# A change to a kernel

A Trainium2 kernel in raw Bass for eight cores. Each change is traced through the code before it is run; then its result is given, and at the end why.

## The reference

~~~python
import jax, jax.numpy as jnp
from jax import lax
import numpy as np
D_MODEL = 2048
BATCH = 16
SEQ = 2048
DEPTH = 1
HEAD_DIM = 128
ATTN_PATTERNS = ((128, 1), (512, 4), (2048, 16))
N_GROUPS = len(ATTN_PATTERNS)
HEADS_PER_GROUP = 4
ATTN_QKV = N_GROUPS * HEADS_PER_GROUP * HEAD_DIM
ATTN_OUT = HEADS_PER_GROUP * HEAD_DIM
BLK = 128
CONV_WIDTH = 1024
CONV_K = 3
MEM_LEN = 256
MEM_HEADS = 4
MEM_HEAD_DIM = 256
MEM_W = MEM_HEADS * MEM_HEAD_DIM
N_BRANCH = 3
EPS = 1e-6
SPLIT_SIZES = (ATTN_QKV, ATTN_QKV, ATTN_QKV, ATTN_OUT,
               CONV_WIDTH, CONV_WIDTH, CONV_WIDTH, CONV_WIDTH,
               MEM_W, MEM_W, N_BRANCH * D_MODEL)
IN_COLS = int(sum(SPLIT_SIZES))
SPLIT_IDX = [int(i) for i in np.cumsum(SPLIT_SIZES)[:-1]]
kernel_name = "hybrid_dilated_attn_shortconv_memory_gated_merge"
def rms_norm(t, g):
    tf = t.astype(jnp.float32)
    y = tf * lax.rsqrt(jnp.mean(tf * tf, axis=-1, keepdims=True) + EPS) * g.astype(jnp.float32)
    return y.astype(t.dtype)
def banded_causal_attn(q, k, v, span):
    N, L, H, E = q.shape
    nb = -(-L // BLK)
    pad = nb * BLK - L
    q = jnp.pad(q, ((0, 0), (0, pad), (0, 0), (0, 0)))
    k = jnp.pad(k, ((0, 0), (BLK, pad), (0, 0), (0, 0)))
    v = jnp.pad(v, ((0, 0), (BLK, pad), (0, 0), (0, 0)))
    qb = q.reshape(N, nb, BLK, H, E)
    def two_blocks(t):
        t = t.reshape(N, nb + 1, BLK, H, E)
        return jnp.concatenate([t[:, :-1], t[:, 1:]], axis=2)
    kb, vb = two_blocks(k), two_blocks(v)
    s = jnp.einsum('nbqhe,nbkhe->nbhqk', qb.astype(jnp.float32), kb.astype(jnp.float32)) * (E ** -0.5)
    qpos = jnp.arange(BLK)[:, None] + BLK
    kpos = jnp.arange(2 * BLK)[None, :]
    rel = qpos - kpos
    band = (rel >= 0) & (rel <= span)
    valid = (jnp.arange(nb)[:, None] * BLK + kpos - BLK) >= 0
    mask = band[None] & valid[:, None, :]
    s = jnp.where(mask[None, :, None], s, -jnp.inf)
    m = jnp.max(s, axis=-1, keepdims=True)
    p = jnp.exp(s - m)
    den = jnp.sum(p, axis=-1, keepdims=True)
    o = jnp.einsum('nbhqk,nbkhe->nbqhe', p / den, vb.astype(jnp.float32))
    lse = (m + jnp.log(den))[..., 0]
    o = o.reshape(N, nb * BLK, H, E)[:, :L]
    lse = lse.transpose(0, 1, 3, 2).reshape(N, nb * BLK, H)[:, :L]
    return o, lse
def dilated_causal_attn(q, k, v, window, dilation):
    B, S, H, E = q.shape
    L = S // dilation
    def to_classes(t):
        return t.reshape(B, L, dilation, H, E).transpose(0, 2, 1, 3, 4).reshape(B * dilation, L, H, E)
    o, lse = banded_causal_attn(to_classes(q), to_classes(k), to_classes(v), window // dilation)
    o = o.reshape(B, dilation, L, H, E).transpose(0, 2, 1, 3, 4).reshape(B, S, H, E)
    lse = lse.reshape(B, dilation, L, H).transpose(0, 2, 1, 3).reshape(B, S, H)
    return o, lse
def setup_inputs(seed: int = 0) -> dict:
    key = jax.random.key(seed)
    ks = jax.random.split(key, 16)
    f32 = jnp.float32
    def w(k, shape, fan_in):
        return jax.random.normal(k, shape, f32) * (fan_in ** -0.5)
    def gain(k, shape):
        return 1.0 + 0.02 * jax.random.normal(k, shape, f32)
    return {
        "x": jax.random.normal(ks[0], (BATCH, SEQ, D_MODEL), f32),
        "mem": jax.random.normal(ks[1], (BATCH, MEM_LEN, D_MODEL), f32),
        "norm_g": gain(ks[2], (D_MODEL,)),
        "mem_norm_g": gain(ks[3], (D_MODEL,)),
        "w_in": w(ks[4], (D_MODEL, IN_COLS), D_MODEL),
        "attn_q_norm": gain(ks[5], (N_GROUPS, HEAD_DIM)),
        "attn_k_norm": gain(ks[6], (N_GROUPS, HEAD_DIM)),
        "conv_w": w(ks[7], (CONV_K, CONV_WIDTH), CONV_K),
        "mem_w_kv": w(ks[8], (D_MODEL, 2 * MEM_W), D_MODEL),
        "mem_q_norm": gain(ks[9], (MEM_HEAD_DIM,)),
        "mem_k_norm": gain(ks[10], (MEM_HEAD_DIM,)),
        "w_br_attn": w(ks[11], (ATTN_OUT, D_MODEL), ATTN_OUT),
        "w_br_conv": w(ks[12], (CONV_WIDTH, D_MODEL), CONV_WIDTH),
        "w_br_mem": w(ks[13], (MEM_W, D_MODEL), MEM_W),
        "w_out": w(ks[14], (D_MODEL, D_MODEL), D_MODEL),
    }
def reference(x, mem, norm_g, mem_norm_g, w_in, attn_q_norm, attn_k_norm, conv_w,
              mem_w_kv, mem_q_norm, mem_k_norm, w_br_attn, w_br_conv, w_br_mem, w_out):
    B, S, D = x.shape
    for _layer in range(DEPTH):
        h = rms_norm(x, norm_g)
        proj = jnp.einsum('bsd,dc->bsc', h, w_in)
        (q, k, v, z_attn, conv_b, conv_c, conv_v, z_conv,
         mem_q, z_mem, gates) = jnp.split(proj, SPLIT_IDX, axis=-1)
        q = q.reshape(B, S, N_GROUPS, HEADS_PER_GROUP, HEAD_DIM)
        k = k.reshape(B, S, N_GROUPS, HEADS_PER_GROUP, HEAD_DIM)
        v = v.reshape(B, S, N_GROUPS, HEADS_PER_GROUP, HEAD_DIM)
        outs, lses = [], []
        for g, (window, dilation) in enumerate(ATTN_PATTERNS):
            qg = rms_norm(q[:, :, g], attn_q_norm[g])
            kg = rms_norm(k[:, :, g], attn_k_norm[g])
            o, lse = dilated_causal_attn(qg, kg, v[:, :, g], window, dilation)
            outs.append(o)
            lses.append(lse)
        alpha = jax.nn.softmax(jnp.stack(lses, axis=0), axis=0)
        a = jnp.sum(alpha[..., None] * jnp.stack(outs, axis=0), axis=0)
        a = a.reshape(B, S, ATTN_OUT).astype(x.dtype) * jax.nn.silu(z_attn)
        u = conv_c * conv_v
        y = sum(conv_w[j] * jnp.pad(u, ((0, 0), (j, 0), (0, 0)))[:, :S] for j in range(CONV_K))
        c = conv_b * y * jax.nn.silu(z_conv)
        mh = rms_norm(mem, mem_norm_g)
        mkv = jnp.einsum('bmd,dc->bmc', mh, mem_w_kv)
        mk, mv = jnp.split(mkv, 2, axis=-1)
        M = mem.shape[1]
        mq = rms_norm(mem_q.reshape(B, S, MEM_HEADS, MEM_HEAD_DIM), mem_q_norm)
        mk = rms_norm(mk.reshape(B, M, MEM_HEADS, MEM_HEAD_DIM), mem_k_norm)
        mv = mv.reshape(B, M, MEM_HEADS, MEM_HEAD_DIM)
        ms = jnp.einsum('bshe,bmhe->bhsm', mq.astype(jnp.float32), mk.astype(jnp.float32)) * (MEM_HEAD_DIM ** -0.5)
        mp = jax.nn.softmax(ms, axis=-1)
        mo = jnp.einsum('bhsm,bmhe->bshe', mp, mv.astype(jnp.float32))
        mo = mo.reshape(B, S, MEM_W).astype(x.dtype) * jax.nn.silu(z_mem)
        gt = jax.nn.sigmoid(gates.astype(jnp.float32).reshape(B, S, N_BRANCH, D)).astype(x.dtype)
        merged = (gt[:, :, 0] * jnp.einsum('bsc,cd->bsd', a, w_br_attn)
                  + gt[:, :, 1] * jnp.einsum('bsc,cd->bsd', c, w_br_conv)
                  + gt[:, :, 2] * jnp.einsum('bsc,cd->bsd', mo, w_br_mem))
        x = x + jnp.einsum('bsd,de->bse', merged, w_out)
    return x
~~~

## The kernel

This version passes the check below. Parts that the changes do not touch are left out, as marked.

~~~python
import contextlib
import numpy as np
import ml_dtypes
import concourse.bass as bass
import concourse.mybir as mybir
from concourse.bass_utils import run_bass_kernel_spmd
F32 = mybir.dt.float32
BF16 = mybir.dt.bfloat16
AF = mybir.ActivationFunctionType
ALU = mybir.AluOpType
S = 2048
D = 2048
NKC = 16
INC = 17408
EPS = 1e-6
NW = 6
DEPTH = NW - 1
C_Q, C_K, C_V, C_ZA = 0, 1536, 3072, 4608
C_CB, C_CC, C_CV, C_CZ = 5120, 6144, 7168, 8192
C_MQ, C_MZ, C_G = 9216, 10240, 11264
DIL = (1, 4, 16)
class _Op:
    __slots__ = ("eng", "fn", "reads", "writes", "is_dma", "token", "pre", "deps", "need_sig", "idx")
class _Chan:
    def __init__(self, sems):
        self.sems = sems
        self.n = 0
def _parts(keys):
    out = []
    for k in keys:
        if isinstance(k, tuple) and k[0] == "bo" and len(k) == 2:
            out.extend(("bo", k[1], c) for c in range(4))
        else:
            out.append(k)
    return tuple(out)
class Prog:
    ENGS = ("pe", "act", "dve", "pool", "sp")
    def __init__(self, dry):
        self.dry = dry
        self.ops = []
    def op(self, eng, fn, reads=(), writes=()):
        if self.dry:
            return
        o = _Op()
        o.eng, o.fn, o.reads, o.writes, o.is_dma = eng, fn, _parts(reads), _parts(writes), False
        o.token = None
        o.pre = None
        self.ops.append(o)
    def dma(self, eng, fn, chan, reads=(), writes=()):
        if self.dry:
            return
        o = _Op()
        o.eng, o.fn, o.reads, o.writes, o.is_dma = eng, fn, _parts(reads), _parts(writes), True
        n = chan.n
        chan.n += 1
        R = len(chan.sems)
        o.token = (chan.sems[n % R], 16 * (n // R + 1))
        o.pre = (chan.sems[n % R], 16 * (n // R)) if n >= R else None
        self.ops.append(o)
    def analyze(self, eng_sems, epoch=4096):
# ... lines 61 to 100 left out
        for o in self.ops:
            if o.need_sig and not o.is_dma:
                n = cnt[o.eng]
                cnt[o.eng] += 1
                sems = eng_sems[o.eng]
                assert n // epoch < len(sems), "not enough engine semaphores"
                o.token = (sems[n // epoch], n % epoch + 1)
        return cnt
    def emit(self, eng_name, eng):
        waited = {}
        for o in self.ops:
            if o.eng != eng_name:
                continue
            toks = [self.ops[d].token for d in o.deps]
            if o.pre is not None:
                toks.append(o.pre)
            for sem, val in toks:
# ... lines 118 to 126 left out
def build(nseq=2, debug=False):
    nc = bass.Bass("TRN2", target_bir_lowering=False)
    def din(name, shape, dt=F32):
        return nc.dram_tensor(name, list(shape), dt, kind="ExternalInput").ap()
# ... lines 131 to 149 left out
    y = nc.dram_tensor("y", [nseq, S, D], F32, kind="ExternalOutput").ap()
    dbg = None
    if debug:
        dbg = nc.dram_tensor("dbg", [128, 36 * 2048], BF16, kind="ExternalOutput").ap()
    def dscr(name, nblk, nk):
        return nc.dram_tensor(name, [nblk, 128, nk, 128], BF16, kind="Internal").ap()
    ws = {
# ... lines 157 to 161 left out
        "out": nc.dram_tensor("ws_out", [16, 128, 4, 512], BF16, kind="Internal").ap(),
    }
    mts = nc.dram_tensor("mts", [4, 128, 16, 512], BF16, kind="Internal").ap()
# ... lines 165 to 174 left out
    with es:
        def sb(name, shape, dt):
            return es.enter_context(nc.sbuf_tensor(name, list(shape), dt))
        hT = sb("hT", [128, 16, 2048], BF16)
        bo = sb("bo", [128, 20, 2048], BF16)
        Db = sb("Db", [128, 4, 2048], BF16)
        wp = sb("wp", [128, NW, 2048], BF16)
        tmp = sb("tmp", [128, 7, 512], F32)
        ub = sb("ub", [128, 2, 514], F32)
# ... lines 184 to 191 left out
        gmq = sb("gmq", [128, 2], F32)
        gmk = sb("gmk", [128, 2], F32)
        cw = sb("cw", [128, 3, 8], F32)
        sml = sb("sml", [128, 16], F32)
        psb = [es.enter_context(nc.psum_tensor("ps%d" % i, [128, 512], F32)) for i in range(8)]
        def sem(name):
            return es.enter_context(nc.semaphore(name))
        eng_sems = {e: [sem("s_%s_%d" % (e, i)) for i in range(6)] for e in ("pe", "act", "dve", "pool")}
        eng_sems["sp"] = []
        ch_w = _Chan([sem("c_w%d" % i) for i in range(NW)])
        ch_cv = _Chan([sem("c_cv%d" % i) for i in range(8)])
        ch_x = _Chan([sem("c_x%d" % i) for i in range(4)])
        ch_st = _Chan([sem("c_st%d" % i) for i in range(4)])
        ch_n = _Chan([sem("c_n%d" % i) for i in range(4)])
        ch_m = _Chan([sem("c_m%d" % i) for i in range(4)])
        ch_c = _Chan([sem("c_c%d" % i) for i in range(4)])
        def emit_all(P, plan):
            ps_idle = list(range(8))
            def ps_alloc():
                assert ps_idle, "all psum banks live"
                return ps_idle.pop(0)
            def ps_free(i):
                assert i not in ps_idle
                ps_idle.append(i)
            def PSB(i):
                return ("ps", i)
            def T(i):
                return tmp[:, i, :]
            def TB(i):
                return tmp[:, i, :].bitcast(BF16)
            def TK(i):
                return ("tmp", i)
            def BO(j, c=None):
                return ("bo", j) if c is None else ("bo", j, c)
            def mm(out, lhsT, rhs, start, stop, reads, writes):
                P.op("pe", lambda e: e.matmul(out, lhsT, rhs, start=start, stop=stop, skip_group_check=True),
                     reads, writes)
            def act(out, in_, func, reads, writes, scale=None, bias=None, accum_out=None):
                kw = {}
                if scale is not None:
                    kw["scale"] = scale
                if bias is not None:
                    kw["bias"] = bias
                if accum_out is not None:
                    kw["accum_out"] = accum_out
                P.op("act", lambda e: e.activation(out=out, in_=in_, func=func, **kw), reads, writes)
            def tt(eng, out, in0, in1, op, reads, writes):
                P.op(eng, lambda e: e.tensor_tensor(out=out, in0=in0, in1=in1, op=op), reads, writes)
            def stt(out, in0, scalar, in1, op0, op1, reads, writes):
                P.op("dve", lambda e: e.scalar_tensor_tensor(out=out, in0=in0, scalar=scalar, in1=in1,
                                                             op0=op0, op1=op1), reads, writes)
            def ts(eng, out, in0, scalar1, op0, reads, writes):
                P.op(eng, lambda e: e.tensor_scalar(out=out, in0=in0, scalar1=scalar1, scalar2=None, op0=op0),
                     reads, writes)
            def cp(eng, out, in_, reads, writes):
                if eng == "act":
                    P.op("act", lambda e: e.activation(out=out, in_=in_, func=AF.Copy), reads, writes)
                else:
                    P.op(eng, lambda e: e.tensor_copy(out=out, in_=in_), reads, writes)
            wst = {"req": [], "issued": 0, "consumed": 0, "conv": 0, "cap": NW, "gate": []}
            CONV_AHEAD = 32
            def w_convert_upto(n):
                paced = wst["cap"] + 3 * max(0, wst["consumed"] - NW) // 2
                while wst["conv"] < min(len(plan), n, paced):
                    for (name, j) in plan[wst["conv"]]:
                        convert(name, j, wst["gate"])
                    wst["conv"] += 1
            def w_issue(n):
                desc = plan[n]
                slot = n % NW
                off = 0
                for (name, j) in desc:
                    nk = wnk[name]
                    dst = wp[:, slot, off * 128:(off + nk) * 128]
                    src = ws[name][j].rearrange("p k c -> p (k c)")
                    P.dma("sp", lambda e, dst=dst, src=src: e.dma_start(out=dst, in_=src), ch_w,
                          reads=[("ws", name, j)], writes=[("w", slot)])
                    off += nk
            def w_prefetch(limit):
                w_convert_upto(limit + CONV_AHEAD - NW)
                while wst["issued"] < min(len(plan), limit):
                    w_issue(wst["issued"])
                    wst["issued"] += 1
            def wget_group(descs, hold=0):
                descs = [tuple(d) for d in descs]
                if P.dry:
                    wst["req"].extend(descs)
                    return [(None, None)] * len(descs)
                n0 = wst["consumed"]
                assert len(descs) <= NW
                for i, d in enumerate(descs):
                    assert plan[n0 + i] == d, (n0 + i, plan[n0 + i], d)
                w_convert_upto(n0 + CONV_AHEAD)
                while wst["issued"] < min(len(plan), n0 + NW - hold):
                    w_issue(wst["issued"])
                    wst["issued"] += 1
                wst["consumed"] += len(descs)
                out = []
                for i in range(len(descs)):
                    slot = (n0 + i) % NW
                    out.append((wp[:, slot, :].rearrange("p (k c) -> p k c", c=128), ("w", slot)))
                return out
            def wget(*desc):
                return wget_group([desc])[0]
            conv_done = set()
            def convert(name, j, gate):
                if (name, j) in conv_done:
                    return
                conv_done.add((name, j))
                dst = ws[name][j]
                src = wsrc[name][j // 4, j % 4] if name == "out" else wsrc[name][j]
                P.dma("pool", lambda e: e.dma_start(out=dst, in_=src), ch_cv, reads=gate, writes=[("ws", name, j)])
            def cdma(dst, src, key):
                P.dma("sp", lambda e: e.dma_start(out=dst, in_=src, allow_slow_non_contiguous=True), ch_c, writes=[key])
            def constants():
                with nc.allow_non_contiguous_dma(reason="tiny const loads"):
                    cdma(gq[:], attn_q_norm.rearrange("g e -> e g"), "gq")
                    cdma(gk[:], attn_k_norm.rearrange("g e -> e g"), "gk")
                    cdma(m01[:], c_m01, "m01")
                    cdma(m2[:], c_m2, "m2")
                    cdma(m0[:], c_m0, "m0")
                    cdma(cw[:], conv_w.rearrange("j (c p) -> p j c", p=128), "cw")
                    cdma(gmq[:], mem_q_norm.rearrange("(e p) -> p e", p=128), "gmq")
                    cdma(gmk[:], mem_k_norm.rearrange("(e p) -> p e", p=128), "gmk")
            if not P.dry:
                cdma(ident[:], c_ident, "ident")
                P.op("dve", lambda e: e.memset(ones[:], 1.0), writes=["ones"])
            def norm_transpose(tiles, xslots, eng, first):
                xs = [bo[:, k:k + 2, :].rearrange("p a b -> p (a b)").bitcast(F32) for k in xslots]
                xk = [[BO(k), BO(k + 1)] for k in xslots]
                order = [i % len(xs) for i in range(len(tiles))]
                if not first:
                    xs.append(Db[:, 2:4, :].rearrange("p a b -> p (a b)").bitcast(F32))
                    xk.append([("mT", k) for k in range(8, 16)])
                    order = [i % 3 for i in range(15)] + [0, 1, 0]
                slot_of = dict(enumerate(order))
                if first:
                    gb, gbk = bo[:, 8:10, :].rearrange("p a b -> p (a b)").bitcast(F32), [BO(8), BO(9)]
                else:
                    gb, gbk = tmp[:, 0:4, :].rearrange("p a b -> p (a b)"), [TK(k) for k in range(4)]
                hb = [Db[:, 0, :], Db[:, 1, :]]
                hbk = [[("mT", k) for k in range(4)], [("mT", k) for k in range(4, 8)]]
                nt = len(tiles)
                chan = ch_n if eng == "pool" else ch_x
                def load(i):
                    src = tiles[i][0]
                    P.dma(eng, lambda e, s3=slot_of[i], src=src: e.dma_start(out=xs[s3], in_=src), chan, writes=xk[slot_of[i]])
                def gain(i):
                    gvec = tiles[i][1]
                    if i == 0 or tiles[i - 1][1] is not gvec:
                        P.dma(eng, lambda e: e.dma_start(out=gb, in_=gvec.partition_broadcast(128)), chan, writes=gbk)
                def stats(i):
                    s3, s = slot_of[i], i % 2
                    ssq = sml[:, s:s + 1]
                    lnv = sml[:, 2 + s:3 + s]
                    rstd = sml[:, 4 + s:5 + s]
                    act(hb[s], xs[s3], AF.Square, xk[s3], hbk[s] + [("ssq", s)], accum_out=ssq)
                    act(lnv, ssq, AF.Ln, [("ssq", s)], [("lnv", s)], scale=1.0 / D, bias=EPS)
                    act(rstd, lnv, AF.Exp, [("lnv", s)], [("rstd", s)], scale=-0.5)
                def scaled(i):
                    s3, s = slot_of[i], i % 2
                    rstd = sml[:, 4 + s:5 + s]
                    stt(hb[s], xs[s3], rstd, gb, ALU.mult, ALU.mult, xk[s3] + gbk + [("rstd", s)], hbk[s])
                def turned(i):
                    s = i % 2
                    dstT, col, dst_keys = tiles[i][2:5]
                    for half in range(2):
                        b_ = ps_alloc()
                        pv = psb[b_][:].bitcast(BF16)
                        for q in range(8):
                            kc = half * 8 + q
                            o_ = pv[:, q * 128:(q + 1) * 128]
                            i_ = hb[s][:, kc * 128:(kc + 1) * 128]
                            P.op("pe", lambda e, o_=o_, i_=i_: e.transpose(o_, i_, ident[:]),
                                 hbk[s] + ["ident"], [PSB(b_)])
                        dst = dstT[:, half * 8:(half + 1) * 8, col:col + 128]
                        srcp = pv.rearrange("p (q t) -> p q t", t=128)
                        cp("act" if half == 0 else "dve", dst, srcp, [], [PSB(b_)] + dst_keys[half])
                        ps_free(b_)
                gain(0)
                for i in range(len(xs)):
                    load(i)
                yield
                for i in range(nt + 1):
                    if i >= 1:
                        turned(i - 1)
                    if first:
                        yield
                    if i < nt:
                        if i:
                            gain(i)
                        stats(i)
                        scaled(i)
                        for k in range(i + 1, nt):
                            if order[k] == order[i]:
                                load(k)
                                break
                    yield
            def HT(*cs):
                return [("hT", half, c) for half in range(2) for c in cs]
            def proj_fm(wv, wk, c):
                b_ = ps_alloc()
                for kc in range(NKC):
                    mm(psb[b_][:], wv[:, kc, :], hT[:, kc, c * 512:(c + 1) * 512], kc == 0, kc == NKC - 1,
                       [wk] + HT(c), [PSB(b_)])
                return b_
            def rms_a(banks, t_sq):
                sqv = TB(t_sq)
                for i, b_ in enumerate(banks):
                    act(sqv[:, i * 512:(i + 1) * 512], psb[b_][:], AF.Square, [], [PSB(b_), TK(t_sq)])
            def rms_b1(banks, t_sq):
                sqv = TB(t_sq)
                n = len(banks)
                sb_ = ps_alloc()
                for i in range(n):
                    mm(psb[sb_][:], ones[:], sqv[:, i * 512:(i + 1) * 512], i == 0, i == n - 1,
                       ["ones", TK(t_sq)], [PSB(sb_)])
                return sb_
            def rms_b2(banks, sb_, gains, outs, out_keys, ndim, t_r, view=None):
                view = view or (lambda a: a)
                act(T(t_r), psb[sb_][:], AF.Ln, [], [PSB(sb_), TK(t_r)], scale=1.0 / ndim, bias=EPS)
                ps_free(sb_)
                act(T(t_r), T(t_r), AF.Exp, [], [TK(t_r)], scale=-0.5)
                for i, b_ in enumerate(banks):
                    stt(outs[i], view(psb[b_][:]), gains[i], view(T(t_r)), ALU.mult, ALU.mult,
                        [TK(t_r)] + gains_keys, [PSB(b_)] + out_keys[i])
                    ps_free(b_)
            pend = []
            def flush_pending():
                todo = pend[:]
                del pend[:]
                for f in todo:
                    f()
            rr = {"n": 0}
            def qk_chunk(wv, wk, c, gain, dst, out_key):
                out, view = dst
                b_ = proj_fm(wv, wk, c)
                flush_pending()
                k = rr["n"] % 2
                rr["n"] += 1
                t_sq, t_r = (0, 1) if k == 0 else (5, 4)
                rms_a([b_], t_sq)
                def fin():
                    sb_ = rms_b1([b_], t_sq)
                    rms_b2([b_], sb_, [gain], [out], [out_key], 128, t_r, view)
                pend.append(fin)
            gains_keys = ["gq", "gk", "gmq", "gmk"]
            def silu_exp(zb, t):
                act(T(t), psb[zb][:], AF.Exp, [], [PSB(zb), TK(t)], scale=-1.0)
                act(T(t), T(t), AF.Ln, [], [TK(t)], bias=1.0)
                act(T(t), T(t), AF.Exp, [], [TK(t)], scale=-1.0)
            ykeys = []
            MK = [("mT", k) for k in range(4)]
            MV = [("mT", k) for k in range(4, 8)]
            def memrows(si):
                if si == 0:
                    return bo[:, 10:12, :].rearrange("p a b -> p (a b)").rearrange("p (k t) -> p k t", t=256), [BO(10), BO(11)]
                return (Db[:, 2:4, :].rearrange("p a b -> p (a b)").rearrange("p (k t) -> p k t", t=256),
                        [("mT", k) for k in range(8, 16)])
            def norms(si, xslots, eng):
                mhT, MH = memrows(si)
                tiles = [(x[si, i * 128:(i + 1) * 128, :], norm_g, hT, i * 128, [[("hT", 0, i // 4)], [("hT", 1, i // 4)]])
                         for i in range(16)]
                tiles += [(mem[si, i * 128:(i + 1) * 128, :], mem_norm_g, mhT, i * 128, [MH, MH]) for i in range(2)]
                return norm_transpose(tiles, xslots, eng, si == 0)
            for si in range(nseq):
# ... lines 458 to 508 left out
                def convw(j):
                    return wget_group([[("in", (cb_ + j * 128) // 128)] for cb_ in (C_CZ, C_CB, C_CC, C_CV)])
                def conv_block(j, wts):
                    (wZ, kZ), (wB, kB), (wC, kC), (wV, kV) = wts
                    for c in range(4):
# ... lines 514 to 520 left out
                        ps_free(bZ)
                        yield
                        bB = proj_fm(wB, kB, c)
                        tt("dve", T(3), psb[bB][:], T(3), ALU.mult, [], [PSB(bB), TK(3)])
                        ps_free(bB)
                        yield
                        bC = proj_fm(wC, kC, c)
                        cp("act", u[:, 2:514], psb[bC][:], [], [PSB(bC), uk])
                        ps_free(bC)
                        yield
                        bV = proj_fm(wV, kV, c)
                        tt("dve", u[:, 2:514], psb[bV][:], u[:, 2:514], ALU.mult, [], [PSB(bV), uk])
# ... lines 533 to 538 left out
                        tt("pool", bo[:, 4 + j, c * 512:(c + 1) * 512], T(2), T(3), ALU.mult, [TK(2), TK(3)],
                           [BO(4 + j)])
                        yield
                sqt, mqt = Db[:, 2, 0:1024], Db[:, 2, 1024:2048]
                pts = [Db[:, 3, 0:1024], Db[:, 3, 1024:2048]]
                MSQ, MMQ = [("mT", 8), ("mT", 9)], [("mT", 10), ("mT", 11)]
                MP = [[("mT", 12), ("mT", 13)], [("mT", 14), ("mT", 15)]]
                def mem_q(u):
                    qb = []
                    for e in range(2):
                        qb.append(proj_fm(u["wq"][e][0], u["wq"][e][1], u["c"]))
                        act(sqt[:, e * 512:(e + 1) * 512], psb[qb[e]][:], AF.Square, [], [PSB(qb[e])] + MSQ)
                    u["qb"] = qb
                def mem_rms(u):
                    sb_ = ps_alloc()
                    for e in range(2):
                        mm(psb[sb_][:], ones[:], sqt[:, e * 512:(e + 1) * 512], e == 0, e == 1, ["ones"] + MSQ,
                           [PSB(sb_)])
                    rms_b2(u["qb"], sb_, [gmq[:, 0:1], gmq[:, 1:2]], [mqt[:, 0:512], mqt[:, 512:1024]],
                           [MMQ, MMQ], 256, 0)
                def mem_scores(u):
                    mh = u["mh"]
                    pk, pT = MP[u["n"] % 2], pts[u["n"] % 2]
                    stb = [ps_alloc(), ps_alloc()]
                    for mt in range(2):
                        for e in range(2):
                            mm(psb[stb[mt]][:], mkT[:, mh * 2 + e, mt * 128:(mt + 1) * 128],
                               mqt[:, e * 512:(e + 1) * 512], e == 0, e == 1, MK + MMQ, [PSB(stb[mt])])
                    for mt in range(2):
                        act(pT[:, mt * 512:(mt + 1) * 512], psb[stb[mt]][:], AF.Exp, [], [PSB(stb[mt])] + pk,
                            scale=256 ** -0.5)
                        ps_free(stb[mt])
# ... lines 571 to 580 left out
                            mm(psb[mob[e]][:], mv[:, mt, mh * 256 + e * 128:mh * 256 + (e + 1) * 128],
                               pT[:, mt * 512:(mt + 1) * 512], mt == 0, mt == 1, MV + pk, [PSB(mob[e])])
                    act(T(1), psb[dnb][:], AF.Ln, [], [PSB(dnb), TK(1)])
                    ps_free(dnb)
                    u["mob"] = mob
                def mem_z(u):
                    u["zb"] = []
                    for e in range(2):
                        zb = proj_fm(u["wz"][e][0], u["wz"][e][1], u["c"])
                        u["zb"].append(zb)
                        act(T(2 + e), psb[zb][:], AF.Exp, [], [PSB(zb), TK(2 + e)], scale=-1.0)
                        act(T(2 + e), T(2 + e), AF.Ln, [], [TK(2 + e)], bias=1.0)
                def mem_gate(u):
                    mh, c = u["mh"], u["c"]
                    cs = slice(c * 512, (c + 1) * 512)
                    for e in range(2):
                        t = 2 + e
                        tt("dve", T(t), T(t), T(1), ALU.add, [TK(1)], [TK(t)])
                        act(T(t), T(t), AF.Exp, [], [TK(t)], scale=-1.0)
                    for e in range(2):
                        t, zb, mb = 2 + e, u["zb"][e], u["mob"][e]
                        tt("dve", T(t), psb[zb][:], T(t), ALU.mult, [], [PSB(zb), TK(t)])
                        ps_free(zb)
                        tt("dve", bo[:, 12 + mh * 2 + e, cs], psb[mb][:], T(t), ALU.mult, [TK(t)],
                           [PSB(mb), BO(12 + mh * 2 + e)])
                        ps_free(mb)
                def mem_wq(mh, hold):
                    return wget_group([[("in", (C_MQ + mh * 256 + e * 128) // 128)] for e in range(2)], hold=hold)
                MEMSTEPS = (((mem_keys, 0), (mem_keys, 1)), ((mem_keys, 2), (mem_keys, 3), (mem_vals, 0)),
                            ((mem_vals, 1),))
                def qk_dst(g, which, row, c):
                    if g == 0:
                        if which:
                            return row[:, c * 512:(c + 1) * 512], None
                        v = row[:, c * 512:(c + 1) * 512].rearrange("p (r i) -> p i r", r=4)
                        return v, lambda a: a.rearrange("p (i r) -> p i r", r=4)
                    d = DIL[g]
                    v = row.rearrange("p (r i) -> p i r", r=d)[:, c * 512 // d:(c + 1) * 512 // d, :]
                    return v, lambda a: a.rearrange("p (i r) -> p i r", r=d)
                for h in range(4):
                    if si == 0 and h:
                        for f_, k_ in MEMSTEPS[h - 1]:
                            f_(k_)
                    qT = [bo[:, 12 + g, :] for g in range(3)]
                    kT = [bo[:, 15 + g, :] for g in range(3)]
                    Vt = [v_.rearrange("p (j e) -> p j e", e=128) for v_ in (bo[:, 18, :], bo[:, 19, :], Db[:, 2, :])]
                    VK = [[BO(18)], [BO(19)], [("mT", k_) for k_ in range(8, 12)]]
                    szc = Db[:, 3, :]
                    ZK = [("mT", k_) for k_ in range(12, 16)]
                    if si == 0 and h == 0:
                        wqk = wget_group([[("in", (cb_ + g * 512) // 128)] for g in range(3) for cb_ in (C_Q, C_K)],
                                         hold=NW)
                        if not P.dry:
                            nrm = norms(0, (0, 2, 4, 6), "sp")
                            next(nrm)
                            constants()
                            for i in range(4):
                                next(nrm)
                                next(nrm)
                                w_prefetch(i + 1)
                            next(nrm)
                            for c in range(4):
                                wst["gate"] = [("hT", 1, c)]
                                wst["cap"] = NW + 1 + 3 * c
                                w_convert_upto(CONV_AHEAD)
                                for i, (wv, wk) in enumerate(wqk):
                                    g, which = i // 2, i % 2
                                    qk_chunk(wv, wk, c, (gq, gk)[which][:, g:g + 1],
                                             qk_dst(g, which, (qT, kT)[which][g], c),
                                             [BO((12, 15)[which] + g)])
                                    if c == 0:
                                        w_prefetch(min(NW, i + 5))
                                    if c == 3:
                                        w_prefetch(NW + i + 1)
                                    if 0 < i < 5:
                                        next(nrm, None)
                                    if i < 4:
                                        next(nrm, None)
                    for g in range(3):
                        for which, cbase, dst, gn, gkey in ((0, C_Q, qT[g], gq, "gq"), (1, C_K, kT[g], gk, "gk")):
                            if si == 0 and h == 0:
                                continue
                            wv, wk = wget(("in", (cbase + g * 512 + h * 128) // 128))
                            if P.dry:
                                continue
                            for c in range(4):
                                qk_chunk(wv, wk, c, gn[:, g:g + 1], qk_dst(g, which, dst, c),
                                         [BO((12 if which == 0 else 15) + g)])
                        wv, wk = wget(("in", (C_V + g * 512 + h * 128) // 128))
                        if P.dry:
                            continue
                        d = DIL[g]
                        nbg_ = 16 // d
                        for jg in range(4):
                            b_ = ps_alloc()
                            for jj in range(4):
                                j = jg * 4 + jj
                                r, blk = j // nbg_, j % nbg_
                                st = blk * 128 * d + r
                                for kc in range(NKC):
                                    mm(psb[b_][:, jj * 128:(jj + 1) * 128], hT[:, kc, st:st + 127 * d + 1:d],
                                       wv[:, kc, :], jj == 0 and kc == 0, jj == 3 and kc == NKC - 1,
                                       [wk] + HT(*((jg,) if d == 1 else (jj,) if d == 4 else range(4))), [PSB(b_)])
                            flush_pending()
                            cp("act" if jg % 2 == 0 else "dve", Vt[g][:, jg * 4:(jg + 1) * 4, :],
                               psb[b_][:].rearrange("p (j e) -> p j e", e=128), [], [PSB(b_)] + VK[g])
                            ps_free(b_)
                    wv, wk = wget(("in", (C_ZA + h * 128) // 128))
                    if P.dry:
                        convw(2 * h)
                        convw(2 * h + 1)
                        if h == 3:
                            mem_wq(0, 4)
                        continue
                    for c in range(4):
                        b_ = proj_fm(wv, wk, c)
                        flush_pending()
                        silu_exp(b_, 2 + c % 2)
                        tt("dve", szc[:, c * 512:(c + 1) * 512], psb[b_][:], T(2 + c % 2), ALU.mult, [TK(2 + c % 2)],
                           [PSB(b_)] + ZK)
                        ps_free(b_)
                    P2 = [TB(6)[:, 0:1024], pc[:]]
                    P2K = [TK(6), "pc"]
                    def as_blocks(v):
                        return v.rearrange("p (b r i) -> p b r i", r=4, i=32)
                    def fronts2():
                        out = []
                        for i in range(4):
                            sc = [(j * 128, 128, kT[2][:, r * 128:(r + 1) * 128], qT[2][:, r * 128:(r + 1) * 128])
                                  for j, r in enumerate(range(4 * i, 4 * i + 4))]
                            out.append((sc, P2[i // 2][:, (i % 2) * 512:(i % 2) * 512 + 512], P2K[i // 2], m2[:], "m2", 2))
                        return out
                    def by_class(b, r0, n):
                        return b[:, r0 * 128:(r0 + n) * 128]
                    def by_block(b, b0, n):
                        return b.rearrange("p (r b i) -> p b r i", r=4, b=4)[:, b0:b0 + n]
                    def back2(c):
                        vals, sums = [], []
                        for half in range(2):
                            pv3 = P2[half].rearrange("p (r q) -> p r q", q=128)[:, :, c * 32:(c + 1) * 32]
                            for j in range(8):
                                r = half * 8 + j
                                pos = slice(r % 4 * 128 + r // 4, (r % 4 + 1) * 128, 4)
                                vals.append((lambda b, pos=pos: b[:, pos], Vt[2][:, r, :], pv3[:, j, :], P2K[half]))
                                sums.append((lambda b, pos=pos: b[:, pos], pv3[:, j, :], P2K[half]))
                        return vals, sums, 2
                    def job0(c, p_, pv_, key):
                        b0 = 4 * c + 2 * p_
                        K = lambda b: kT[0][:, b * 128:(b + 1) * 128]
                        Q = lambda b, n: by_block(qT[0][:, c * 512:(c + 1) * 512], b - 4 * c, n)
                        B = lambda b, n: lambda a: by_block(a, b, n)
# ... lines 732 to 764 left out
                    for f_ in fronts2():
                        fronts.append(f_)
                        backs.append(None)
                    for c in range(4):
                        for kind in range(4):
                            slot_ = (0, 5, 1)[len(fronts) % 3]
                            pv_ = TB(slot_)[:, 0:512]
                            sc, bk = (job0 if kind < 2 else job1)(c, kind % 2, pv_, TK(slot_))
# ... lines 773 to 778 left out
                    def job_front(idx):
                        sc, pv_, key, mask, mkey, g_ = fronts[idx]
                        sb_ = ps_alloc()
                        for ti, (o_, n_, ka, qa) in enumerate(sc):
                            o4 = psb[sb_][:, o_:o_ + n_]
                            mm(as_blocks(o4) if g_ == 0 else o4, ka, qa, ti == 0, ti == len(sc) - 1,
                               [BO(12 + g_), BO(15 + g_)], [PSB(sb_)])
                        act(pv_, psb[sb_][:], AF.Exp, [], [PSB(sb_), key], scale=128 ** -0.5)
                        ps_free(sb_)
                        tt("dve", pv_, pv_, mask, ALU.mult, [mkey], [key])
                    def job_back(idx):
                        if backs[idx] is None:
                            return
                        c, parts, opens, closes = backs[idx]
# ... lines 793 to 795 left out
                        for pi, (vals, sums, g_) in enumerate(parts):
                            first, last = opens and pi == 0, closes and pi == len(parts) - 1
                            for i, (pos, va, rhs, key) in enumerate(vals):
                                mm(pos(psb[numb][:]), va, rhs, first and i == 0, last and i == len(vals) - 1,
                                   [key] + VK[g_], [PSB(numb)])
                            for i, (pos, rhs, key) in enumerate(sums):
                                mm(pos(psb[denb][:]), ones[:], rhs, first and i == 0, last and i == len(sums) - 1,
                                   [key, "ones"], [PSB(denb)])
                        if closes:
# ... lines 805 to 814 left out
                    NJ = len(fronts)
                    def attention():
                        for idx in range(NJ + 2):
                            if idx < NJ:
                                job_front(idx)
                            if idx >= 2:
                                job_back(idx - 2)
                            yield
                    steps = attention()
                    for j in (2 * h, 2 * h + 1):
# ... lines 825 to 827 left out
                        for n_, _ in enumerate(conv_block(j, wc)):
                            next(steps, None)
                            if j == 7 and n_ == 10:
                                prev = {"n": 0, "mh": 0, "c": 0, "wq": wqs}
# ... lines 832 to 863 left out
                if debug and si == 0 and not P.dry:
                    P.dma("sp", lambda e: e.dma_start(out=dbg[:, 0:16 * 2048], in_=hT[:].rearrange("p a b -> p (a b)")),
                          ch_st, reads=HT(0, 1, 2, 3), writes=["dbg0"])
                    P.dma("sp", lambda e: e.dma_start(out=dbg[:, 16 * 2048:36 * 2048],
# ... lines 868 to 871 left out
                def mt_store(dc, c):
                    r = (dc * 4 + c) % 16
                    P.dma("sp", lambda e, r=r, c=c, dc=dc: e.dma_start(out=mts[c][:, dc, :], in_=mT[:, r, :]),
                          ch_m, reads=[("mT", r)], writes=[("mts", c)])
                def mt_load(c):
                    P.dma("sp", lambda e, c=c: e.dma_start(out=bo[:, 0:16, c * 512:(c + 1) * 512], in_=mts[c]),
                          ch_m, reads=[("mts", c)], writes=[BO(j, c) for j in range(16)])
                for dc in range(16):
                    n0 = wst["consumed"]
                    wts = wget_group([[("in", (C_G + br * 2048 + dc * 128) // 128)] for br in range(3)]
                                     + [[("ba", dc), ("bc", dc)], [("bm", dc)]])
# ... lines 883 to 885 left out
                    for c in range(4):
                        cs = slice(c * 512, (c + 1) * 512)
                        gb_ = []
                        for br in range(3):
                            gb_.append(proj_fm(wts[br][0], wts[br][1], c))
                            if c == 3:
                                w_prefetch(n0 + br + 1 + NW)
                        while late:
                            late.pop(0)()
# ... lines 895 to 900 left out
                        if c == 3:
                            w_prefetch(n0 + 4 + NW)
                        for k in range(8):
                            mm(psb[ab[2]][:], wM[:, k, :], bo[:, 12 + k, cs], k == 0, k == 7, [kM, BO(12 + k, c)],
                               [PSB(ab[2])])
                        if c == 3:
                            w_prefetch(n0 + 5 + NW)
                        for br in range(3):
                            act(T(br), psb[gb_[br]][:], AF.Sigmoid, [], [PSB(gb_[br]), TK(br)])
# ... lines 910 to 921 left out
                XR = [(T(k), TK(k)) for k in (4, 5, 6)]
                XR += [(pc[:].bitcast(F32), "pc"), (ub[:, 0, 0:512], ("ub", 0)), (ub[:, 1, 0:512], ("ub", 1))]
                def xload(n):
                    nbk, t = groups[n]
                    xt, xk = XR[n % 6]
                    P.dma("sp", lambda e, xt=xt, rows=slice(t * 128, (t + 1) * 128),
                          cols=slice(nbk * 512, (nbk + 1) * 512), si=si: e.dma_start(out=xt, in_=x[si, rows, cols]),
                          ch_x, writes=[xk])
# ... lines 930 to 935 left out
                EDGES = [(0, 1)] + [(t,) for t in range(2, 13)] + [(13, 14, 15)]
                for nbk in range(4):
                    n0 = wst["consumed"]
                    wo = wget_group([[("out", nbk * 4 + q)] for q in range(4)])
                    if P.dry:
# ... lines 941 to 943 left out
                    for seg in EDGES:
                        obs = [ps_alloc() for _ in seg]
                        for q in range(4):
# ... lines 947 to 952 left out
                            if seg[-1] == 15:
                                w_prefetch(n0 + q + 1 + NW)
                        for t, ob in zip(seg, obs):
                            n = nbk * 16 + t
# ... lines 957 to 959 left out
                            P.dma("sp", lambda e, xt=xt, rows=slice(t * 128, (t + 1) * 128),
                                  cols=slice(nbk * 512, (nbk + 1) * 512), si=si: e.dma_start(out=y[si, rows, cols],
                                                                                             in_=xt),
                                  ch_st, reads=[xk], writes=[("y", len(ykeys))])
                            ykeys.append(("y", len(ykeys)))
                            if n + 4 < 64:
                                xload(n + 4)
                            if n == 1:
                                mt_load(3)
                            if n % 3 == 0 and n != 3:
                                next(nxt, None)
                for _ in nxt:
                    pass
            if not P.dry:
                P.op("sp", lambda e: e.nop(), reads=ykeys + ["dbg0", "dbg1"], writes=[])
            return wst["req"]
        plan = emit_all(Prog(dry=True), None)
        P = Prog(dry=False)
        emit_all(P, plan)
# ... lines 979 to 981 left out
            def _(e):
                P.emit("pe", e)
            @block.scalar
            def _(e):
                P.emit("act", e)
            @block.vector
            def _(e):
                P.emit("dve", e)
            @block.gpsimd
            def _(e):
                P.emit("pool", e)
            @block.sync
            def _(e):
                P.emit("sp", e)
    return nc
def _consts():
    bf = ml_dtypes.bfloat16
    k = np.arange(128)[:, None]
    q = np.arange(128)[None, :]
    prev = (k >= q).astype(np.float32)
    cur = (k <= q).astype(np.float32)
# ... lines 1003 to 1012 left out
_WNAMES = ("norm_g", "mem_norm_g", "w_in", "attn_q_norm", "attn_k_norm", "conv_w", "mem_w_kv",
           "mem_q_norm", "mem_k_norm", "w_br_attn", "w_br_conv", "w_br_mem", "w_out")
def kernel(**inputs):
# ... lines 1016 to 1018 left out
    B = x.shape[0]
# ... lines 1020 to 1032 left out
~~~

## The check

Each version is built for the chip and then run in the instruction-level simulator with its race detector on. The run must end, and the outputs must be finite and agree with the reference within bounds. A version can fail by a data race, a semaphore race, a deadlock, NaN or inf, wrong values, a read of memory that it has not written, or a refusal by the build. The simulator fills memory that was never written with NaN and refuses most reads of bytes that still belong to an earlier tile.

## Change 1, to the kernel above

~~~diff
--- before.py
+++ after.py
@@ -248,7 +248,7 @@
                     P.op("act", lambda e: e.activation(out=out, in_=in_, func=AF.Copy), reads, writes)
                 else:
                     P.op(eng, lambda e: e.tensor_copy(out=out, in_=in_), reads, writes)
-            wst = {"req": [], "issued": 0, "consumed": 0, "conv": 0, "cap": NW, "gate": []}
+            wst = {"req": [], "issued": 0, "consumed": 0, "conv": 0, "cap": 3, "gate": []}
             CONV_AHEAD = 32
             def w_convert_upto(n):
                 paced = wst["cap"] + 3 * max(0, wst["consumed"] - NW) // 2
@@ -368,24 +368,36 @@
                         srcp = pv.rearrange("p (q t) -> p q t", t=128)
                         cp("act" if half == 0 else "dve", dst, srcp, [], [PSB(b_)] + dst_keys[half])
                         ps_free(b_)
+                def prepared(i):
+                    if i:
+                        gain(i)
+                    stats(i)
+                    scaled(i)
+                    for k in range(i + 1, nt):
+                        if order[k] == order[i]:
+                            load(k)
+                            break
+                load(0)
                 gain(0)
-                for i in range(len(xs)):
+                for i in range(1, len(xs)):
                     load(i)
                 yield
+                if first:
+                    for i in range(0, nt, 4):
+                        n = min(4, nt - i)
+                        for k in range(n + 2):
+                            if k >= 2:
+                                turned(i + k - 2)
+                                yield
+                            if k < n:
+                                prepared(i + k)
+                                yield
+                    return
                 for i in range(nt + 1):
                     if i >= 1:
                         turned(i - 1)
-                    if first:
-                        yield
                     if i < nt:
-                        if i:
-                            gain(i)
-                        stats(i)
-                        scaled(i)
-                        for k in range(i + 1, nt):
-                            if order[k] == order[i]:
-                                load(k)
-                                break
+                        prepared(i)
                     yield
             def HT(*cs):
                 return [("hT", half, c) for half in range(2) for c in cs]
@@ -637,11 +649,12 @@
                             for i in range(4):
                                 next(nrm)
                                 next(nrm)
+                                wst["gate"] = [("hT", 1, 0)]
+                                wst["cap"] = 3 + i
                                 w_prefetch(i + 1)
-                            next(nrm)
                             for c in range(4):
                                 wst["gate"] = [("hT", 1, c)]
-                                wst["cap"] = NW + 1 + 3 * c
+                                wst["cap"] = NW + (0, 1, 3, 6)[c]
                                 w_convert_upto(CONV_AHEAD)
                                 for i, (wv, wk) in enumerate(wqk):
                                     g, which = i // 2, i % 2
@@ -652,9 +665,7 @@
                                         w_prefetch(min(NW, i + 5))
                                     if c == 3:
                                         w_prefetch(NW + i + 1)
-                                    if 0 < i < 5:
-                                        next(nrm, None)
-                                    if i < 4:
+                                    for _ in range((1, 1, 2, 2, 1, 1)[i]):
                                         next(nrm, None)
                     for g in range(3):
                         for which, cbase, dst, gn, gkey in ((0, C_Q, qT[g], gq, "gq"), (1, C_K, kT[g], gk, "gk")):
~~~

### Trace

**Step 1. The diff in order.**
- `wst` starts with `"cap": 3` instead of NW = 6. This paces `convert` (Pool DMAs, `ch_cv`) into the DRAM scratch `ws`.
- `prepared(i)` gathers gain, stats, scaled and the reload. `load(0)` now precedes `gain(0)` on the issuing queue and its channel. The `first` path gets blocks of four tiles, touching `hb` (Db rows 0 and 1), `sml`, `gb`, the `xs` slots and `hT`. The other path calls `prepared`.
- The prologue sets the gate to `("hT", 1, 0)` and cap to `3 + i`, and drops one `next(nrm)`.
- In the chunk loop, cap becomes `NW + (0, 1, 3, 6)[c]`.
- The per-weight `next` counts become `(1, 1, 2, 2, 1, 1)[i]`.

**Step 2. Does the generator deliver the columns of hT before `proj_fm` reads them?** For `nt` = 18 the blocks start at 0, 4, 8, 12 and 16. The first `next` stops at the yield after the loads. Block 0 has n = 4 and k = 0..5. Its yields follow prep 0; prep 1; turn 0; prep 2; turn 1; prep 3; turn 2; turn 3. That is eight yields, and the prologue makes 4 × 2 = 8 calls. Tiles 0 to 3 (columns 0 to 511) are therefore turned before c = 0, and the removed `next` is not missed.

Within c = 0 the counts sum to 1+1+2+2+1+1 = 8. Weight 0 gives prep 4, weight 1 prep 5, weight 2 turn 4 and prep 6, weight 3 turn 5 and prep 7, weight 4 turn 6, weight 5 turn 7. All of block 4..7 is emitted before `proj_fm(..., 1)`. Chunk c = 1 emits 8..11 and c = 2 emits 12..15, so `HT(3)` is complete before c = 3.

In c = 3 the block has n = 2: prep 16, prep 17, turn 16, turn 17. Four yields use up weights 0 to 2, and the fifth call ends at `return`. The calls there are `next(nrm, None)`, so no StopIteration escapes. The mem rows in bo 10 and 11 are complete before h = 1 calls `mem_keys`.

**Step 3. Can running two tiles ahead overwrite a half-used `hb`?** The slot is `i % 2`. prep 2 writes slot 0 after turn 0; prep 3 writes slot 1 after turn 1. At the block border, prep 4 writes slot 0 after turn 2, and prep 5 slot 1 after turn 3. In the last block prep 16 follows turn 14, and prep 17 follows turn 15. The transposes read `hbk[s]`, while Square and the `stt` write it, so every reuse is declared. `ssq`, `lnv` and `rstd` are consumed inside the same `prepared` call under keys with `s`.

**Step 4. The input slots and the gain vector.** With `xslots` (0, 2, 4, 6), `order` is `i % 4`. prep 0 reloads tile 4 into slot 0 after `scaled(0)`; prep 12 reloads tile 16; prep 13 reloads 17; prep 14 onward find no k. Each load writes `xk`, which `stats` and `scaled` read. The gain changes only at i = 16: prep 15 with its `scaled` is emitted earlier, and the DMA writes `gbk` before `scaled(16)` reads it. Moving `load(0)` ahead of `gain(0)` only exchanges two channel numbers. Both writes still precede `prepared(0)`, and each DMA takes its own `n` in `P.dma`.

**Step 5. The non-first path.** Each trip does `turned(i - 1)`, then `prepared(i)`, then one yield, with the same contents and yield count as before. The initial loads cover slots 0, 1 and 2 once each.

**Step 6. Is every weight tile converted before `w_issue` reads it?** `w_issue` has no check of its own, so a cap that is too low would read `ws` before any write. The opening `wget_group` with hold = 6 converts three entries with an empty gate, issues none and leaves consumed = 6. Hence paced = cap + 0.
- i = 0: cap 3, conv 3, issue plan[0].
- i = 1: cap 4, conv 4, issue plan[1].
- i = 2: cap 5, issue plan[2].
- i = 3: cap 6, conv 6, issue plan[3].
- c = 0: cap 6. `min(NW, i + 5)` gives 5, then 6: plan[4] and plan[5], both converted. Weight 4 is issued at i = 0 and weight 5 at i = 1, ahead of their reads.
- c = 1, 2, 3: cap 7, 9, 12.
- c = 3: `w_prefetch(NW + i + 1)` runs from 7 to 12, so the last issue is plan[11], with conv = 12. The margin is zero, but it is met.

**Step 7. Does that hold afterward?** With n0 consumed, paced is 12 + 3(n0 − 6)//2 and the issue limit of `wget_group` is at most n0 + 6. n0 = 6: 12 against 12. n0 = 7: 13 against 13. n0 = 8: 15 against 14. n0 = 9: 16 against 15. n0 = 10 (a conv group of four): 18 against 16. n0 = 14: 24 against 20. The gap widens. In the gates, a limit of n0 + 11 goes with consumed n0 + 5, again m + 6. `CONV_AHEAD` of 32 lies above these limits. Any prefetch in the unprinted part of the conv loop cannot be checked; six slots suggest the same m + 6 bound.

**Step 8. Does the early gate close a waiting cycle?** At i = 0 the gate names `("hT", 1, 0)` before tile 0 is turned, yet cap 3 adds no conversion, so nothing uses it. At i = 1 plan[3] is converted after turn 0, whose Vector copy wrote that key. Turn 1 later writes the same key, so it may wait for the Pool DMA, which waits only for turn 0. Plan[4] comes after turn 1, and plan[5] after turn 3. Each wait points to an operation earlier in the single `ops` list, and each engine emits in that list's order, so no cycle can form from dependencies on earlier entries. How `analyze` forms those edges is unprinted. The conversion does not actually touch hT, so this edge guards no bytes.

SP issues plan[3] after load 7; that load needs only `scaled(3)`. It does not depend on a later SP instruction.

**Step 9. PSUM and operands.** `turned` takes one bank and frees it before its yield; `pend` holds one projection bank across yields. With a new projection and the `rms_b1` bank, about three are live, below eight. Bank use carries `PSB` keys. No instruction has a new operand form, and no buffer grows.

**Step 10. Weighing.** The riskiest new access is the SP read of plan[11] from `ws` in c = 3; `wst["cap"] = NW + (0, 1, 3, 6)[c]` closes it with exactly 12 conversions. The next is the reuse of `hb`, closed by `turned(i + k - 2)` coming before `prepared(i + k)`. No fault stands, so the forecast is a pass. What doubt remains lies in the unprinted `analyze` and conv lines.

Verdict before the run: it passes the check (chance of passing: 94 in 100).

### Result

The version passed the check. It also gave the right result on a Trainium2 chip.

## Why change 1 passed

A near version produced NaN or inf:

~~~text
NonfiniteError: ws_in has 262144 nan elements, 100%
~~~

From that version to this one:

~~~diff
--- before.py
+++ after.py
@@ -655,5 +655,5 @@
                             for c in range(4):
                                 wst["gate"] = [("hT", 1, c)]
-                                wst["cap"] = NW + (0, 1, 3, 5)[c]
+                                wst["cap"] = NW + (0, 1, 3, 6)[c]
                                 w_convert_upto(CONV_AHEAD)
                                 for i, (wv, wk) in enumerate(wqk):
~~~

The easiest place to break was the weight issue during chunk `c == 3`. `w_issue` does not check that a tile was converted. It only reads the key `("ws", name, j)`, and a key that no earlier operation wrote cannot give a wait. By then `consumed` is 6, so `paced` equals `cap` plus 0. `w_prefetch(NW + i + 1)` runs from 7 to 12, and at i = 5 it issues plan[11], the twelfth tile. `wst["cap"] = NW + (0, 1, 3, 6)[c]` sets the cap to 12 at c = 3, so exactly twelve tiles are converted and the margin is zero. The old `NW + 1 + 3 * c` gave 16.

The near version had 5 as the last number. Its cap of 11 left plan[11] unconverted when SP issued the load, so the DMA read scratch that had never been written. The message agrees: 262144 is 128 × 16 × 128, one whole block of sixteen k-tiles, and 100% of it was NaN. By the order of `wget_group` calls this is likely the `C_CB` block of the first `convw`; the message names only `ws_in`.

Later groups hold because `paced` grows by 3/2 per tile consumed while the printed issue limits grow by one. The rule comes from the code; the NaN filling comes from the check. The near version on a chip: not run.

The trace in hindsight. The forecast was right. Step 6 decided it: "the last issue is plan[11], with conv = 12. The margin is zero, but it is met." The near version's run confirms that one conversion fewer fails.

Step 8 has one false phrase: load 7 "needs only `scaled(3)`". It is the ninth transfer on `ch_x` (n = 8), so `o.pre` also makes it wait for 32 on the first semaphore, which is load 3's completion; `scaled(3)` already implies that, so the conclusion stands.

Steps 7 and 8 rested partly on left-out lines: any conv-loop prefetches, where the m + 6 bound was a guess, and `analyze`. The pass shows that neither caused a fault in the simulated run, though it does not prove the m + 6 bound, and the chip run gave the right result.

To carry over. When a pacing cap on a producer is lowered, count the producer's entries against the highest index the consumer issues at each stage, because here an issue ahead of its conversion has no writer to wait for.
